# A change to a kernel

A Trainium2 kernel in raw Bass. Each change is traced through the code before it is run; then its result is given, and at the end why.

## The inputs

From the reference program:

~~~python
D_MODEL = 1024
BATCH = 1
SEQ = 512
DEPTH = 1
HEAD_DIM = 64
DSA_HEADS = 8
DSA_LATENT = 128
IDX_HEADS = 8
IDX_DIM = 32
DSA_TOPK_MAX = 256
NSA_HEADS = 8
NSA_KV_HEADS = 2
NSA_GROUP = NSA_HEADS // NSA_KV_HEADS
CMP_LEN = 32
CMP_STRIDE = 16
CMP_HIDDEN = 128
SLC_LEN = 64
SLC_TOPN = 16
WINDOW = 512
FORCE_BONUS = 1e6
Q_BLOCK = 128
D_FF = 4 * D_MODEL
RMS_EPS = 1e-6
NEG_INF = -1e30
WIDTH_A = DSA_HEADS * HEAD_DIM
WIDTH_B = NSA_HEADS * HEAD_DIM
NSA_KV_W = NSA_KV_HEADS * HEAD_DIM
COL_SIZES = (WIDTH_A, DSA_LATENT, IDX_HEADS * IDX_DIM, IDX_DIM, IDX_HEADS,
             WIDTH_B, 6 * NSA_KV_W, 3 * NSA_HEADS, 2 * D_MODEL)
D_IN = WIDTH_A + DSA_LATENT + IDX_HEADS * IDX_DIM + IDX_DIM + IDX_HEADS + WIDTH_B + 6 * NSA_KV_W + 3 * NSA_HEADS + 2 * D_MODEL
kernel_name = "hybrid_dsa_nsa_gated_block"
_drawn_inputs = setup_inputs
def setup_inputs(seed: int = 0) -> dict:
    key = jax.random.key(seed)
    ks = jax.random.split(key, 24)
    f32 = jnp.float32
    L, dh = DEPTH, HEAD_DIM
    def nrm(k, shape, scale):
        return jax.random.normal(k, shape, f32) * scale
    def gain(k, n):
        return 1.0 + 0.05 * jax.random.normal(k, (DEPTH, n), f32)
    return {
        "x": nrm(ks[0], (BATCH, SEQ, D_MODEL), 1.0),
        "g_mix": gain(ks[1], D_MODEL),
        "w_in": nrm(ks[2], (L, D_MODEL, D_IN), D_MODEL ** -0.5),
        "g_q_a": gain(ks[3], dh),
        "g_k_a": gain(ks[4], dh),
        "g_lat_a": gain(ks[5], DSA_LATENT),
        "w_uk_a": nrm(ks[6], (L, DSA_LATENT, dh), DSA_LATENT ** -0.5),
        "w_uv_a": nrm(ks[7], (L, DSA_LATENT, dh), DSA_LATENT ** -0.5),
        "g_q_b": gain(ks[8], dh),
        "g_kc_b": gain(ks[9], dh),
        "g_ks_b": gain(ks[10], dh),
        "g_kw_b": gain(ks[11], dh),
        "pe_cmp_b": nrm(ks[12], (L, CMP_LEN, dh), 0.1),
        "phi_k1_b": nrm(ks[13], (L, CMP_LEN * dh, CMP_HIDDEN), (CMP_LEN * dh) ** -0.5),
        "phi_k2_b": nrm(ks[14], (L, CMP_HIDDEN, dh), CMP_HIDDEN ** -0.5),
        "phi_v1_b": nrm(ks[15], (L, CMP_LEN * dh, CMP_HIDDEN), (CMP_LEN * dh) ** -0.5),
        "phi_v2_b": nrm(ks[16], (L, CMP_HIDDEN, dh), CMP_HIDDEN ** -0.5),
        "w_up_a": nrm(ks[17], (L, WIDTH_A, D_MODEL), WIDTH_A ** -0.5),
        "w_up_b": nrm(ks[18], (L, WIDTH_B, D_MODEL), WIDTH_B ** -0.5),
        "w_out": nrm(ks[19], (L, D_MODEL, D_MODEL), D_MODEL ** -0.5),
        "g_mlp": gain(ks[20], D_MODEL),
        "w_ff1": nrm(ks[21], (L, D_MODEL, D_FF), D_MODEL ** -0.5),
        "w_ff2": nrm(ks[22], (L, D_FF, D_MODEL), D_FF ** -0.5),
    }
def setup_inputs(seed=0):
    import zlib
    import numpy as np
    out = dict(_drawn_inputs(seed))
    spreads = {}
    factors = {'g_q_a': 5.941,
     'g_k_a': 7.701,
     'g_lat_a': 3.301,
     'g_q_b': 8.0,
     'g_kc_b': 23.464,
     'g_ks_b': 8.0,
     'g_kw_b': 8.0,
     'pe_cmp_b': 3.113}
    for name, (base, spread) in spreads.items():
        noise = np.random.default_rng([zlib.crc32(name.encode()), seed]).standard_normal(out[name].shape)
        drawn = base * np.exp(spread * noise) if base else spread * noise
        out[name] = __import__('jax').numpy.asarray(drawn.astype(out[name].dtype))
    for name, factor in factors.items():
        out[name] = (out[name] * factor).astype(out[name].dtype)
    return out
~~~

## The kernel

This version passes the check below. Parts that the changes do not touch are left out, as marked.

~~~python
from contextlib import ExitStack
import concourse.bass as bass
from concourse import mybir
F32 = mybir.dt.float32
F32R = mybir.dt.float32r
ALU = mybir.AluOpType
ACT = mybir.ActivationFunctionType
AX = mybir.AxisListType
P = 128
BANK = 512
SLC_LEN, SLC_TOPN, WINDOW, TOPK_MAX = 64, 16, 512, 256
CMP_LEN, CMP_STRIDE = 32, 16
EPS = 1e-6
# ... lines 14 to 21 stand in the diff
    def __init__(self):
        self.uses = [0] * 8
        self.at = {}
    def use(self, key, bank):
        self.uses[bank] += 1
        self.at[key] = (bank, self.uses[bank])
    def __getitem__(self, key):
        return self.at[key]
def hybrid_layer(nc, x, g_mix, w_in, g_q_a, g_k_a, g_lat_a, w_uk_a, w_uv_a, g_q_b, g_kc_b, g_ks_b, g_kw_b,
                 pe_cmp_b, phi_k1_b, phi_k2_b, phi_v1_b, phi_v2_b, w_up_a, w_up_b, w_out, g_mlp, w_ff1, w_ff2,
                 out):
    _, S, D = x.shape
    DH = g_q_a.shape[1]
    LAT = g_lat_a.shape[1]
    WA, WB = w_up_a.shape[1], w_up_b.shape[1]
    H = WA // DH
    KH = 2
    G = H // KH
    IH, ID = 8, 32
    FF = w_ff1.shape[2]
    HID = phi_k1_b.shape[2]
    TT = S // P
    KT = D // P
    NCMP = (S - CMP_LEN) // CMP_STRIDE + 1
    CP = NCMP + 1
# ... lines 47 to 49 left out
    KVW = KH * DH
    Q_A = 0
    IDX = WA
# ... lines 53 to 60 stand in the diff
    w_out_k = ktiles(w_out[0])
# ... lines 62 to 75 stand in the diff
            if i % 4 == 0:
# ... lines 77 to 87 left out
    SLC, WIN, DSA = range(3)
# ... lines 89 to 92 left out
    def step(*what):
        script.append(what)
    atoms = [(t, k) for t, tile in enumerate(tiles) for k in range(tile[4])]
# ... lines 96 to 102 stand in the diff
            next_atom += 1
            p = tiles[t][3]
# ... lines 105 to 115 stand in the diff
            late.setdefault(s0 + i, []).append((kind, tt))
        late.setdefault(2 * TT * H + PV_LAG + 2 + tt, []).append(("oT", 1, tt))
    for u in range(NU + PV_LAG):
# ... lines 119 to 124 left out
        for what in late.pop(u, []):
# ... lines 126 to 133 stand in the diff
            step("pv", u - PV_LAG)
# ... lines 135 to 147 left out
    bank = Banks()
    bank.use("gains", 0)
    for tt in range(TT):
        for hf in range(2):
            bank.use(("hT", tt, hf), 2 * tt + hf)
    def use_set(prefix, s, count=4):
        for i in range(count):
            bank.use((*prefix, i), 4 * s + i % 4)
# ... lines 156 to 162 stand in the diff
        bank.use(("cmpT", i), 4 + (1 + i) % 4)
    for g in range(KH):
# ... lines 165 to 182 stand in the diff
        bank.use(key, rings[ring][turn[ring] % 2])
        turn[ring] += 1
    for kind, *a in script:
        if kind == "qk":
            use_ring("S", ("S", a[0]))
# ... lines 188 to 194 stand in the diff
        elif kind == "pv" and a[0] % H == 0:
# ... lines 196 to 200 left out
    for tt in range(TT):
        for hf in range(2):
# ... lines 203 to 207 left out
        for _ in range(FF // P // 8 - 1):
            bank.use(("ff1 later", b), b)
    for b in range(8):
# ... lines 211 to 217 stand in the diff
        released[tile[3]] = ("full", ("tile", t))
# ... lines 219 to 222 left out
    with ExitStack() as ctx:
        def sem(name):
            return ctx.enter_context(nc.semaphore(name))
        psum = ctx.enter_context(nc.psum_tensor("psum", [P, 8, BANK], F32))
        base = (nc.sbuf_base + 511) // 512 * 512
        names = set()
        def place(name, shape, at, dt=F32):
            assert name not in names
            names.add(name)
            return nc.alloc_sbuf_tensor_at(name, shape, dt, offset=base + at)
        K = 1024
        stage = place("stage", [P, 2, 2048], 0)
        w_hi = place("w_hi", [P, 2, 2048], 16 * K, F32R)
        w_lo = place("w_lo", [P, 2, 2048], 32 * K, F32R)
        hT_hi = place("hT_hi", [P, KT, S], 48 * K, F32R)
        hT_lo = place("hT_lo", [P, KT, S], 64 * K, F32R)
# ... lines 239 to 247 left out
        R_GMIX, R_GMLP, R_LAT = 0, KT, 2 * KT
        R_QA, R_KA, R_QB, R_KS, R_KW, R_KC = range(2 * KT + 1, 2 * KT + 7)
# ... lines 250 to 255 left out
        q_scale = place_small("q_scale", [P, H])
# ... lines 257 to 261 left out
        xvar = place_small("xvar", [P, 2 * TT])
# ... lines 263 to 270 stand in the diff
        nvar = place_small("nvar", [P, at])
        nrstd = place_small("nrstd", [P, at])
# ... lines 273 to 277 left out
        gate_b = place_small("gate_b", [P, TT, 3 * H])
        cmp_max = place_small("cmp_max", [P, TT * H])
        cmp_sum = place_small("cmp_sum", [P, TT * H])
        kc = place_small("kc", [CP * KH, DH])
        kcT = place_small("kcT", [P, KH * CP])
        hid = place_small("hid", [P, 2, KH, NCMP])
        gel = place_small("gel", [P, 2, KH, NCMP])
        gel_k = place_small("gel_k", [P, KH, CP])
        phi2 = place_small("phi2", [P, 2, DH])
        w_ukv = place_small("w_ukv", [P, 2, DH])
        small = (small + 511) // 512 * 512
        hf = place("hf", [P, 2, BANK], small)
        Z = small + 4 * K
# ... lines 291 to 295 left out
        qbT = place("qbT", [P, H // 2, S], Z + 24 * K)
        p_kv2 = place("p_kv2", [P, TT, PROJ[C_KV2][1]], Z + 32 * K)
        p_q = place("p_q", [P, TT, H * DH], Z + 39 * K)
        cmp_dup = place("cmp_dup", [P, 2, TT, KH, 2, DH], Z + 47 * K)
        ks_dup = place("ks_dup", [P, TT, KH, 2, DH], Z + 55 * K)
        kw_dup = place("kw_dup", [P, TT, KH, 2, DH], Z + 59 * K)
        ka_dup = place("ka_dup", [P, TT, 2, DH], Z + 63 * K)
        ki_dup = place("ki_dup", [P, TT, G, ID], Z + 65 * K)
        qaT = place("qaT", [P, H // 2, S], Z + 67 * K)
        kaT = place("kaT", [P, S], Z + 75 * K)
        ksT = place("ksT", [P, KH, S], Z + 77 * K)
        kwT = place("kwT", [P, KH, S], Z + 81 * K)
# ... lines 308 to 311 left out
        score = place("score", [P, 9 * P], Z + 95 * K)
# ... lines 313 to 323 stand in the diff
        gel_v = place("gel_v", [P, KH, G, CP], Z + 15 * K)
        kc_dup = place("kc_dup", [CP * KH, 2, DH], Z + 38 * K + 512)
# ... lines 326 to 328 left out
        oT_hi = [place(f"oT_hi{m}", [P, 4, S], Z + k * K, F32R) for m, k in enumerate((67, 24))]
        oT_lo = [place(f"oT_lo{m}", [P, 4, S], Z + k * K, F32R) for m, k in enumerate((48, 77))]
# ... lines 331 to 355 left out
        h_lo_done = sem("h_lo_done")
# ... lines 357 to 363 stand in the diff
        score_masked = sem("score_masked")
# ... lines 365 to 370 stand in the diff
        cmp_exp = sem("cmp_exp")
# ... lines 372 to 384 left out
            def link(ins):
                count[0] += 1
                ins.then_inc(semaphore, 1)
                eng.wait_ge(semaphore, count[0])
            return link
        def wait_full(eng, key):
            b, n = bank[key]
            eng.wait_ge(bank_full[b], n)
            return psum[:, b, :]
        def wait_drained(eng, key):
            b, n = bank[key]
            eng.wait_ge(bank_drained[b], n)
        def drained(ins, key):
            ins.then_inc(bank_drained[bank[key][0]], 1)
# ... lines 399 to 495 left out
        def _(pool):
# ... lines 497 to 523 left out
            def rstd(name):
                i, cols = NORMS[name]
                rows = CP * KH if name == "kc" else P
                n = cols.stop - cols.start
                pool.wait_ge(norm_summed, i)
                nc.gpsimd.tensor_tensor(nrstd[0:rows, cols], nvar[0:rows, cols], neg_half[0:rows, 0:n], ALU.pow)\
                    .then_inc(norm_rstd, 1)
# ... lines 531 to 533 left out
            for t in range(2):
                for d in range(2):
                    nc.gpsimd.tensor_copy(cmp_dup[:, t, :, :, d, :],
                                          p_kv1[:, :, t * KVW:(t + 1) * KVW]
                                          .rearrange("p t (g d) -> p t g d", g=KH)).then_inc(ev["cmp_dup"], 1)
            rstd("ks")
            rstd("ka")
            for tt in range(1, TT):
                pool.wait_ge(index_added, IH * tt)
# ... lines 543 to 550 stand in the diff
        @block.scalar
        def _(se):
            link = chained(se, act_chain)
            def copy(dst, src, scale=1.0):
                return nc.scalar.activation(dst, src, ACT.Copy, scale=scale)
            def round_panel(p, part=None):
                se.wait_ge(stage_loaded[p % 2], 16 * (p // 2 + 1))
                if p >= 2:
                    wait_released(se, p - 2)
                cols, count = panel_part(p, part)
                copy(w_hi[:, p % 2, cols], stage[:, p % 2, cols]).then_inc(hi_done, count)
# ... lines 562 to 566 left out
            def squares(name, src, dst):
                i, _ = NORMS[name]
                if i >= 2:
                    se.wait_ge(norm_summed, i - 1)
                nc.scalar.activation(dst, src, ACT.Square).then_inc(norm_squared, 1)
            def drain_proj(c, dst):
                for tt in range(TT):
                    ps = wait_full(se, ("proj", c, tt))
                    drained(copy(dst[:, tt, :], ps[:, 0:PROJ[c][1]]), ("proj", c, tt))
            def drain_T(key, dst, gain=None):
                ps = wait_full(se, key)
                scale = 1.0 if gain is None else gains[:, gain:gain + 1]
                drained(copy(dst, ps[:, 0:dst.shape[1]], scale), key)
# ... lines 580 to 612 left out
            def relu_unit(u):
# ... lines 614 to 618 left out
                drained(nc.scalar.activation(relu[:, u % 2, 0:w], ps[:, 0:w], ACT.Relu), ("index", u))
            for u in range(len(INDEX_UNITS)):
                if u == 0:
                    for g in range(KH):
# ... lines 623 to 662 stand in the diff
                    w = (units[s][1] + 1) * P
# ... lines 664 to 667 left out
                elif kind == "pT" and drains_probT(a[0]) == "scalar":
# ... lines 669 to 673 left out
                    drained(copy(probT[:, u % 2, 0:w], ps[:, 0:w]), ("PT", u))
                elif kind == "qaT":
                    drain_tok(("qaT", a[0]), qaT, a[0], R_QA)
                elif kind == "cmpS":
                    tt, = a
                    se.wait_ge(cmp_soft_in, tt + 1)
                    nc.scalar.activation(cmp_e[:, tt, :, :], cmp_e[:, tt, :, :], ACT.Exp).then_inc(cmp_exp, 1)
                elif kind == "cmpPT":
# ... lines 682 to 687 stand in the diff
                        t = tile_at[("gate", m, i)]
# ... lines 689 to 693 left out
                elif kind == "tile":
                    t, k = a
                    what, m, i, _, nk, _ = tiles[t]
# ... lines 697 to 702 stand in the diff
# ... lines 703 to 740 left out
        def _(ve):
            link = chained(ve, dve_chain)
            tt_op = nc.vector.tensor_tensor
            def split_panel(p, part=None):
                cols, count = panel_part(p, part)
                ve.wait_ge(hi_done, PARTS * (p + 1) if part is None else PARTS * p + part + 1)
                tt_op(w_lo[:, p % 2, cols], stage[:, p % 2, cols], w_hi[:, p % 2, cols].bitcast(F32), ALU.subtract)\
                    .then_inc(split_done, count)
# ... lines 749 to 755 left out
            def drain_h(i, tt, key, row):
                for hfl in range(2):
# ... lines 758 to 762 left out
                    drained(tt_op(hf[:, j % 2, :].rearrange("p (k t) -> p k t", k=4), ps.rearrange("p (k t) -> p k t", k=4),
                                  g[:, :, None].to_broadcast([P, 4, P]), ALU.mult), (key, tt, hfl))
                for hfl in range(2):
                    j = i + hfl
                    ve.wait_ge(h_hi_done, j + 1)
                    tok = slice(tt * P, (tt + 1) * P)
# ... lines 769 to 785 stand in the diff
            drained(nc.vector.tensor_copy(gains[:, :], ps[:, 0:NG]), "gains")
            ve.wait_ge(bank_drained[b], 1)
            for tt in range(TT):
# ... lines 789 to 791 left out
                if tt == 1:
                    split_panel(0)
# ... lines 794 to 800 stand in the diff
                                         float(IH ** -0.5 * ID ** -0.5), None, ALU.mult))
            split_panel(3)
# ... lines 803 to 813 stand in the diff
            drained(nc.vector.tensor_copy(kv_a[:, :, :], ps.rearrange("p (t n) -> p t n", t=TT)), ("kv_a", 0))
            for i in range(4):
                t, g = divmod(i, KH)
                ps = wait_full(ve, ("cmpT", i))
                for par in range(2):
                    rows = slice(par * DH, (par + 1) * DH)
                    for v in range(2):
# ... lines 821 to 824 left out
                        if par and v:
# ... lines 826 to 832 stand in the diff
            for u, (tt, h) in enumerate(INDEX_UNITS):
# ... lines 834 to 838 left out
                else:
                    ve.wait_ge(index_added, u)
                    ins = nc.vector.scalar_tensor_tensor(out=dst, in0=relu[:, u % 2, 0:w], scalar=wi[:, tt, h:h + 1],
# ... lines 842 to 851 stand in the diff
                drained(nc.vector.tensor_copy(hid[:, t, :, :].rearrange("p g c -> p (g c)"), ps[:, 0:KH * NCMP]),
                        ("hidden", t))
                wait_drained(ve, ("hidden", t))
            link(tt_op(gel[:, :, :, :], hid[:, :, :, :], hid[:, :, :, :], ALU.mult))
            link(nc.vector.tensor_scalar(gel[:, :, :, :], gel[:, :, :, :], GELU_CUBE, 1.0, ALU.mult, ALU.add))
            tt_op(gel[:, :, :, :], gel[:, :, :, :], hid[:, :, :, :], ALU.mult).then_inc(ev["gelu_in"], 1)
            ve.wait_ge(ev["tanh"], 1)
            link(nc.vector.tensor_scalar(gel[:, :, :, :], gel[:, :, :, :], 1.0, 0.5, ALU.add, ALU.mult))
            ve.wait_ge(consts, CONSTS_ALL)
            link(tt_op(gel_k[:, :, 0:NCMP], gel[:, 0, :, :], hid[:, 0, :, :], ALU.mult))
# ... lines 862 to 902 stand in the diff
                    br, tt, h = units[s]
# ... lines 904 to 924 left out
                elif kind == "pT" and drains_probT(a[0]) == "vector":
                    u, = a
                    w = (units[u][1] + 1) * P
# ... lines 928 to 933 stand in the diff
                    for par in range(2):
                        ps = wait_full(ve, ("cmpS", tt, par))
                        drained(tt_op(e[:, par:H:2, :], ps[:, 0:H // 2 * CP].rearrange("p (h c) -> p h c", c=CP),
# ... lines 937 to 1038 left out
        def _(te):
            mm = nc.tensor.matmul
            def open_bank(key):
                b, n = bank[key]
                if n >= 2:
                    te.wait_ge(bank_drained[b], n - 1)
                return psum[:, b, :]
            def full(ins, key):
                ins.then_inc(bank_full[bank[key][0]], 1)
            def product(dst, a_h, a_l, b_h, b_l, start, stop):
                mm(dst, a_h, b_h, start=start, stop=False)
                mm(dst, a_h, b_l, start=False, stop=False)
                return mm(dst, a_l, b_h, start=False, stop=stop)
# ... lines 1052 to 1066 left out
            def transposes(key, blocks):
                dst = open_bank(key)
                for i, src in enumerate(blocks):
                    rows, cols = src.shape
                    last = nc.tensor.transpose(dst[0:cols, i * rows:(i + 1) * rows], src, ident[0:rows, 0:rows])
                full(last, key)
# ... lines 1073 to 1083 left out
            def proj(c, half):
                keys = [("proj", c, tt) for tt in range(TT)]
                natural_panel(2 * c + half, keys, [hT_hi[:, k, :] for k in range(KT)],
                              [hT_lo[:, k, :] for k in range(KT)], half)
# ... lines 1088 to 1091 left out
            te.wait_ge(ev["cn"], 1)
            transposes(("T_idx", 0), [p_idx[:, tt, 0:LAT] for tt in range(TT)])
            for i in range(2):
                transposes(("T_idx", 1 + i), [p_idx[:, tt, LAT + i * P:LAT + (i + 1) * P] for tt in range(TT)])
# ... lines 1096 to 1102 stand in the diff
            for tt in range(TT):
                last = mm(dst[:, tt * P:(tt + 1) * P], cT[:, tt * P:(tt + 1) * P],
                          w_ukv[:, :, :].rearrange("p a d -> p (a d)"), start=True, stop=True)
            full(last, ("kv_a", 0))
            te.wait_ge(ev["cmp_dup"], 4)
# ... lines 1108 to 1111 left out
            te.wait_ge(ev["ks_dup"], 1)
# ... lines 1113 to 1116 left out
            for u, (tt, h) in enumerate(INDEX_UNITS):
                rows = slice(h % 4 * ID, (h % 4 + 1) * ID)
# ... lines 1119 to 1131 stand in the diff
                    wait_drained(te, ("cmpT", KH * t + g))
                dst = open_bank(("hidden", t))
                for j in range(CMP_LEN // 2):
                    v = j // 8
# ... lines 1136 to 1173 stand in the diff
                    full(mm(open_bank(("S", s))[:, 0:w], q[rows, h // 2, tt * P:(tt + 1) * P], k,
# ... lines 1175 to 1179 left out
                elif kind == "pv":
                    u, = a
# ... lines 1182 to 1187 stand in the diff
                        v = {SLC: p_kv2[:, j, h // G * DH:(h // G + 1) * DH],
                             WIN: p_kv2[:, j, 2 * KVW + h // G * DH:2 * KVW + (h // G + 1) * DH],
                             DSA: kv_a[:, j, DH:2 * DH]}[br]
                        last = mm(dst, probT[:, u % 2, j * P:(j + 1) * P], v, start=j == 0, stop=j == tt)
                    if h == H - 1:
# ... lines 1193 to 1203 stand in the diff
                        for hh in range(H // 2):
                            cols = slice((2 * hh + par) // G * CP, (2 * hh + par) // G * CP + CP)
                            last = mm(dst[:, hh * CP:(hh + 1) * CP], qbT[rows, hh, tt * P:(tt + 1) * P],
# ... lines 1207 to 1212 left out
                                               for i in range(KH)])
# ... lines 1214 to 1219 stand in the diff
                                  vc_diag[:, i, :, :].rearrange("p i d -> p (i d)"), start=True, stop=True)
# ... lines 1221 to 1225 left out
                elif kind == "tile":
                    t, k = a
                    what, m, i, p, nk, c0 = tiles[t]
                    if what == "up" and i == 0 and k == 0:
                        for tt in range(TT):
                            wait_drained(te, ("oT", m, tt))
# ... lines 1232 to 1241 stand in the diff
                for half in range(2):
# ... lines 1243 to 1295 left out
def kernel(**inputs):
# ... lines 1297 to 1301 left out
    for name in _INS:
        a = np.ascontiguousarray(inputs[name])
        arrays[f"in_{name}"] = a
        args.append(nc.dram_tensor(f"in_{name}", a.shape, mybir.dt.from_np(a.dtype), kind="ExternalInput").ap())
# ... lines 1306 to 1309 left out
~~~

## The check

Each version is built for the chip and then run in the instruction-level simulator with its race detector on. The run must end, and the outputs must be finite and agree with the reference within bounds. A version can fail by a data race, a semaphore race, a deadlock, NaN or inf, wrong values, a read of memory that it has not written, or a refusal by the build. The simulator fills memory that was never written with NaN and refuses most reads of bytes that still belong to an earlier tile.

## Change 1, to the kernel above

~~~diff
--- before.py
+++ after.py
@@ -14,8 +14,9 @@
 MASKED = 1e33
 FUTURE = -3.0e38
 TAKEN = -3.4e38
-FILL = ((2, 2, 2, 1), (2, 2, 2, 1), (1, 1, 1, 0), (2, 2, 2, 2))
-TAIL = 6
+FILL = ((2, 2, 2, 2), (2, 2, 2, 2), (1, 1, 1, 2), (2, 2, 2, 2))
+SIGMOID_FILL = 10
+TAIL = 9
 PARTS = 4
 GELU_IN, GELU_CUBE = 0.7978845608028654, 0.044715
 class Banks:
@@ -53,8 +54,8 @@
     Q_B = IDX + LAT + IH * ID + ID + IH
     KV = Q_B + WB
     GATE_M = KV + 6 * KVW + 3 * H
-    C_IDX, C_KV1, C_KV2, C_QB, C_QA = range(5)
-    PROJ = [(IDX, Q_B - IDX), (KV, 3 * KVW), (KV + 3 * KVW, 3 * KVW + 3 * H), (Q_B, WB), (Q_A, WA)]
+    C_IDX, C_KV1, C_QB, C_KV2 = range(4)
+    PROJ = [(IDX, Q_B - IDX), (KV, 3 * KVW), (Q_B, WB), (KV + 3 * KVW, 3 * KVW + 3 * H)]
     def ktiles(w, n=None):
         return w.rearrange("(k p) n -> p k n", p=P)
     w_in_k, w_ff1_k, w_ff2_k = ktiles(w_in[0]), ktiles(w_ff1[0]), ktiles(w_ff2[0])
@@ -62,14 +63,18 @@
     panels = []
     for c0, n in PROJ:
         panels += [(w_in_k[:, 4 * hf:4 * hf + 4, c0:c0 + n], 4, n) for hf in range(2)]
-    TILE0 = len(panels)
     tiles = []
-    for m in (1, 0):
+    def gate_tiles(m):
         for i in range(KT):
             if i % 2 == 0:
                 c0 = GATE_M + m * D + i * P
                 panels.append((w_in_k[:, :, c0:c0 + 2 * P], KT, 2 * P))
             tiles.append(("gate", m, i, len(panels) - 1, KT, i % 2 * P))
+    gate_tiles(1)
+    for hf in range(2):
+        panels.append((w_in_k[:, :, Q_A + hf * 2 * P:Q_A + (hf + 1) * 2 * P], KT, 2 * P))
+        tiles += [("qa", hf, tt, len(panels) - 1, KT // 2, 0) for tt in range(TT)]
+    gate_tiles(0)
     for m in (1, 0):
         up_k = ktiles((w_up_a, w_up_b)[m][0])
         for i in range(KT):
@@ -96,7 +101,7 @@
     UP_A_ATOM = min(i for i, (t, _) in enumerate(atoms) if t == tile_at[("up", 0, 0)])
     next_atom = 0
     parts = []
-    def fill(n, until=UP_A_ATOM):
+    def fill(n, until=UP_A_ATOM, now=None):
         nonlocal next_atom
         for _ in range(min(n, until - next_atom)):
             t, k = atoms[next_atom]
@@ -105,11 +110,20 @@
             while any(part[0] <= p for part in parts):
                 step("split", *parts.pop(0))
             step("tile", t, k)
+            if now is None and parts and k % 2:
+                step("split", *parts.pop(0))
+            if tiles[t][0] == "qa" and k == tiles[t][4] - 1:
+                hf, tt = tiles[t][1:3]
+                late.setdefault(now + 1, []).append(("qa_sum", hf, tt))
+                late.setdefault(now + 3, []).append(("qa_scale", hf, tt))
+                if hf:
+                    late.setdefault(now + 4, []).append(("qaT", tt))
             if k == tiles[t][4] - 1 and (t + 1 == len(tiles) or tiles[t + 1][3] != p):
                 parts.extend((p + 2, i) for i in range(PARTS))
     SIGMOID_B = 2 * TT * H + 2
     rounds = [(tt, k) for tt in range(TT - 1, 0, -1) for k in range(TOPK // 8)]
-    late = {2 + 2 * tt: [("qaT", tt)] for tt in range(TT)}
+    late = {2: [("kc",)], 3: [("kw",)], 4: [("gate_b",)], 5: [("kw_dup",)],
+            7: [("kcT",), ("kwT", 0)], 8: [("kwT", 1)]}
     for tt in range(TT):
         s0 = (tt + 1) * H + PV_LAG + 1
         for i, kind in enumerate(("cmpS", "cmp_norm", "cmpPT", "cmpO")):
@@ -126,8 +140,8 @@
             step(*what)
         if u == SIGMOID_B:
             step("sigmoid", 1)
-            fill(8)
-        fill(FILL[min(u // (TT * H), 3)][u // H % TT])
+            fill(SIGMOID_FILL, now=u)
+        fill(FILL[min(u // (TT * H), 3)][u // H % TT], now=u)
         if parts:
             step("split", *parts.pop(0))
         if u >= PV_LAG:
@@ -156,7 +170,7 @@
     use_set(("proj", C_IDX), 0)
     use_set(("proj", C_KV1), 1)
     use_set(("T_idx",), 0)
-    use_set(("proj", C_KV2), 0)
+    use_set(("proj", C_QB), 0)
     INDEX_UNITS = [(tt, h) for tt in range(1, TT) for h in range(IH)]
     use_set(("kv_a",), 1, 1)
     for i in range(4):
@@ -165,18 +179,12 @@
         bank.use(("ksT", g), 4 + (5 + g) % 4)
     for u in range(len(INDEX_UNITS)):
         bank.use(("index", u), 4 + (7 + u) % 4)
-    use_set(("proj", C_QB), 1)
+    use_set(("proj", C_KV2), 1)
     bank.use("kaT", 0)
-    for g in range(KH):
-        bank.use(("kwT", g), 1 + g)
     for t in range(2):
-        bank.use(("hidden", t), (3 + t) % 4)
-    use_set(("proj", C_QA), 0)
-    for i in range(4):
-        bank.use(("qbT", i), 4 + i)
-    bank.use("kc", 4)
-    bank.use("vc", 5)
-    bank.use("kcT", 6)
+        bank.use(("hidden", t), 1 + t)
+    for tt in range(TT):
+        bank.use(("qbT", tt), (3 + tt) % 4)
     rings = {"O": (0, 1), "S": (2, 3), "PT": (4, 5), "tile": (6, 7)}
     turn = dict.fromkeys(rings, 0)
     def use_ring(ring, key):
@@ -188,7 +196,12 @@
         elif kind == "cmpS":
             for par in range(2):
                 use_ring("S", ("cmpS", a[0], par))
-        elif kind in ("cmpPT", "cmpO", "qaT", "oT"):
+        elif kind == "kc":
+            use_ring("S", "kc")
+            use_ring("S", "vc")
+        elif kind == "kcT":
+            use_ring("S", "kcT")
+        elif kind in ("kwT", "cmpPT", "cmpO", "qaT", "oT"):
             use_ring("S", (kind, *a))
         elif kind == "pT":
             use_ring("PT", ("PT", a[0]))
@@ -211,7 +224,7 @@
         bank.use(("y", b), b)
     released = {}
     halves = 0
-    for c in range(5):
+    for c in range(len(PROJ)):
         halves += 1
         released[2 * c], released[2 * c + 1] = ("half", halves), ("full", ("proj", c, 3))
     for t, tile in enumerate(tiles):
@@ -263,8 +276,9 @@
         xrstd = place_small("xrstd", [P, 2 * TT])
         NORMS = {}
         at = 0
-        for name, n in (("c", TT), ("ks", TT * KH), ("ka", TT), ("kw", TT * KH), ("qb", TT * H), ("kc", 1),
-                        ("qa", TT * H)):
+        sizes = [("c", TT), ("ks", TT * KH), ("ka", TT)] + [(f"qb{tt}", H) for tt in range(TT)]
+        sizes += [("kc", 1), ("kw", TT * KH)] + [(f"qa{hf}{tt}", H // 2) for hf in range(2) for tt in range(TT)]
+        for name, n in sizes:
             NORMS[name] = (len(NORMS) + 1, slice(at, at + n))
             at += n
         nss = place_small("nss", [P, at])
@@ -313,11 +327,12 @@
         prob = place("prob", [P, 3, S], Z + 100 * K)
         probT = place("probT", [P, 2, S], Z + 106 * K)
         square = place("square", [P, TT * H * DH], Z + 100 * K)
+        square_late = place("square_late", [P, S], Z + 110 * K)
         relu = place("relu", [P, 2, S], Z + 108 * K)
         o_a = place("o_a", [P, TT, H * DH], Z + 39 * K)
         cmp_e = place("cmp_e", [P, TT, H, CP], Z + 47 * K)
         cmp_pT = place("cmp_pT", [P, KH, S], Z + 51 * K)
-        phi1 = [place(f"phi1_{i}", [P, CMP_LEN // 2, HID], Z + at * K) for i, at in ((0, 67), (1, 39))]
+        phi1 = [place(f"phi1_{i}", [P, CMP_LEN // 2, HID], Z + at * K) for i, at in ((0, 67), (1, 24))]
         qiT = place("qiT", [P, 2, S], Z + 91 * K)
         kiT = place("kiT", [P, S], Z + 87 * K)
         vc_diag = place("vc_diag", [P, KH, G, DH], Z + 13 * K)
@@ -357,7 +372,7 @@
         norm_squared = sem("norm_squared")
         norm_summed = sem("norm_summed")
         norm_rstd = sem("norm_rstd")
-        ev_names = ["cn", "ki_dup", "cmp_dup", "ks_dup", "ka_dup", "kw_dup", "qb_n", "qa_n", "kc_dup", "gelu_in",
+        ev_names = ["cn", "ki_dup", "cmp_dup", "ks_dup", "ka_dup", "kw_dup", "kc_dup", "gelu_in",
                     "tanh", "gelu", "gate_exp", "gate_b"]
         ev = {n: sem("ev_" + n) for n in ev_names}
         index_added = sem("index_added")
@@ -365,6 +380,8 @@
         exp_done = sem("exp_done")
         pv_done = sem("pv_done")
         oT_hi_done = sem("oT_hi_done")
+        qb_scaled = sem("qb_scaled")
+        qa_scaled = sem("qa_scaled")
         sigmoids = sem("sigmoids")
         mixed = sem("mixed")
         cmp_soft_in = sem("cmp_soft_in")
@@ -543,8 +560,9 @@
                 diag = score[:, score_at[tt] + tt * P:score_at[tt] + (tt + 1) * P]
                 nc.gpsimd.affine_select(out=diag, in_=diag, compare_op=ALU.is_ge, fill=FUTURE, base=0,
                                         pattern=[[-1, P]], channel_multiplier=1).then_inc(score_masked, 1)
-            for name in ("kw", "qb", "kc", "qa"):
-                rstd(name)
+            for name in NORMS:
+                if name not in ("c", "ks", "ka"):
+                    rstd(name)
             for tt in range(TT):
                 rstd_of_x(TT + tt)
         CONSTS_ALL = 2 + 1 + 2 * H + 3 + 1
@@ -623,40 +641,27 @@
                         drain_T(("ksT", g), ksT[:, g, :], R_KS)
                 relu_unit(u)
             round_panel(7)
-            drain_proj(C_KV2, p_kv2)
-            for tt in range(TT):
-                wait_drained(se, ("proj", C_KV2, tt))
-            squares("kw", p_kv2[:, :, KVW:2 * KVW], square[:, 0:TT * KVW].rearrange("p (t n) -> p t n", t=TT))
-            nc.scalar.activation(gate_b[:, :, :], p_kv2[:, :, 3 * KVW:], ACT.Exp, scale=-1.0)\
-                .then_inc(ev["gate_exp"], 1)
+            for tt in range(TT):
+                ps = wait_full(se, ("proj", C_QB, tt))
+                drained(copy(p_q[:, tt, :], ps), ("proj", C_QB, tt))
+                i, _ = NORMS["ka"]
+                se.wait_ge(norm_summed, i)
+                wait_drained(se, ("proj", C_QB, tt))
+                nc.scalar.activation(square[:, tt * S:(tt + 1) * S], p_q[:, tt, :], ACT.Square)\
+                    .then_inc(norm_squared, 1)
             round_panel(8)
             drain_T("kaT", kaT[:, :], R_KA)
-            for g in range(KH):
-                drain_T(("kwT", g), kwT[:, g, :], R_KW)
             se.wait_ge(ev["gelu_in"], 1)
             nc.scalar.activation(gel[:, :, :, :], gel[:, :, :, :], ACT.Tanh, scale=GELU_IN).then_inc(ev["tanh"], 1)
-            round_panel(9)
-            drain_proj(C_QB, p_q)
-            for tt in range(TT):
-                wait_drained(se, ("proj", C_QB, tt))
-            pq = p_q[:, :, :].rearrange("p t n -> p (t n)")
-            squares("qb", pq, square[:, :])
-            round_panel(10)
-            for i in range(4):
-                drain_T(("qbT", i), qbT[:, i, :], R_QB)
-            wait_drained(se, "kc")
-            squares("kc", kc[:, :], square[0:CP * KH, 0:DH])
-            round_panel(11)
-            drain_proj(C_QA, p_q)
-            for tt in range(TT):
-                wait_drained(se, ("proj", C_QA, tt))
-            squares("qa", pq, square[:, :])
-            drain_T("kcT", kcT[:, :], R_KC)
             def drain_tok(key, dst, tt, gain=None):
                 n = dst.shape[1]
                 ps = wait_full(se, key)[:, 0:n * P].rearrange("p (k t) -> p k t", k=n)
                 scale = 1.0 if gain is None else gains[:, gain:gain + 1]
                 drained(copy(dst[:, :, tt * P:(tt + 1) * P], ps, scale), key)
+            for tt in range(TT):
+                drain_tok(("qbT", tt), qbT, tt, R_QB)
+            round_panel(9)
+            drain_proj(C_KV2, p_kv2)
             for kind, *a in script:
                 if kind == "qk":
                     s, = a
@@ -682,6 +687,19 @@
                     drain_tok(("cmpPT", a[0]), cmp_pT, a[0])
                 elif kind == "oT":
                     round_oT(se, copy, *a)
+                elif kind == "kc":
+                    wait_drained(se, "kc")
+                    squares("kc", kc[:, :], square_late[0:CP * KH, 0:DH])
+                elif kind == "kw":
+                    wait_drained(se, ("proj", C_KV2, TT - 1))
+                    squares("kw", p_kv2[:, :, KVW:2 * KVW], square_late[:, :].rearrange("p (t n) -> p t n", t=TT))
+                elif kind == "gate_b":
+                    nc.scalar.activation(gate_b[:, :, :], p_kv2[:, :, 3 * KVW:], ACT.Exp, scale=-1.0)\
+                        .then_inc(ev["gate_exp"], 1)
+                elif kind == "kcT":
+                    drain_T("kcT", kcT[:, :], R_KC)
+                elif kind == "kwT":
+                    drain_T(("kwT", a[0]), kwT[:, a[0], :], R_KW)
                 elif kind == "sigmoid":
                     m, = a
                     for i in range(KT):
@@ -697,6 +715,12 @@
                     if k == nk - 1 and what == "gate":
                         ps = wait_full(se, ("tile", t))
                         drained(copy(merge[m][i][:, :], ps), ("tile", t))
+                    elif k == nk - 1 and what == "qa":
+                        ps = wait_full(se, ("tile", t))
+                        q = p_q[:, i, m * 2 * P:(m + 1) * 2 * P]
+                        drained(copy(q, ps[:, 0:2 * P]), ("tile", t))
+                        wait_drained(se, ("tile", t))
+                        squares(f"qa{m}{i}", q, square_late[:, 0:2 * P])
                     elif k == nk - 1 and m == 0:
                         se.wait_ge(mixed, i + 1)
                         copy(mT_hi[:, i, :], merge[0][i][:, :]).then_inc(m_hi_done, 1)
@@ -769,17 +793,23 @@
                     tt_op(hT_lo[:, 4 * hfl:4 * hfl + 4, tok],
                           hf[:, j % 2, :].rearrange("p (k t) -> p k t", k=4),
                           hT_hi[:, 4 * hfl:4 * hfl + 4, tok].bitcast(F32), ALU.subtract).then_inc(h_lo_done, 1)
-            def norm(name, n, count, src=None):
+            def norm_sum(name, n, squared):
                 i, cols = NORMS[name]
-                rows = CP * KH if name == "kc" else P
+                rows = squared.shape[0]
                 ve.wait_ge(norm_squared, i)
-                link(nc.vector.tensor_reduce(nss[0:rows, cols],
-                                             square[0:rows, 0:count * n].rearrange("p (a n) -> p a n", n=n),
+                link(nc.vector.tensor_reduce(nss[0:rows, cols], squared.rearrange("p (a n) -> p a n", n=n),
                                              AX.X, ALU.add))
                 nc.vector.tensor_scalar(nvar[0:rows, cols], nss[0:rows, cols], 1.0 / n, EPS, ALU.mult, ALU.add)\
                     .then_inc(norm_summed, 1)
+            def rstd_of(name):
+                i, cols = NORMS[name]
                 ve.wait_ge(norm_rstd, i)
-                return nrstd[0:rows, cols]
+                return nrstd[0:CP * KH if name == "kc" else P, cols]
+            def scale_q(name, q, heads):
+                r = rstd_of(name)
+                link(tt_op(r, r, q_scale[:, heads], ALU.mult))
+                q3 = q.rearrange("p (h d) -> p h d", d=DH)
+                return tt_op(q3, q3, r[:, :, None].to_broadcast([P, q3.shape[1], DH]), ALU.mult)
             ve.wait_ge(consts, 2)
             b, _ = bank["gains"]
             ps = wait_full(ve, "gains")
@@ -794,7 +824,8 @@
             drain_h(2 * TT - 2, TT - 1, "hT", R_GMIX)
             split_panel(1)
             split_panel(2)
-            r = norm("c", LAT, TT)
+            norm_sum("c", LAT, square[:, 0:TT * LAT])
+            r = rstd_of("c")
             c = p_idx[:, :, 0:LAT]
             tt_op(c, c, r[:, :, None].to_broadcast([P, TT, LAT]), ALU.mult).then_inc(ev["cn"], 1)
             link(nc.vector.tensor_scalar(wi[:, :, :], p_idx[:, :, LAT + IH * ID + ID:],
@@ -803,11 +834,12 @@
             split_panel(4)
             split_panel(5)
             def scale_dup(name, dst, src):
-                r = norm(name, DH, TT * KH)
+                r = rstd_of(name)
                 r = r.rearrange("p (t g) -> p t g", g=KH)[:, :, :, None].to_broadcast([P, TT, KH, DH])
                 src = src.rearrange("p t (g d) -> p t g d", g=KH)
                 link(tt_op(dst[:, :, :, 0, :], src, r, ALU.mult))
                 tt_op(dst[:, :, :, 1, :], src, r, ALU.mult).then_inc(ev[name + "_dup"], 1)
+            norm_sum("ks", DH, square[:, 0:TT * KVW])
             scale_dup("ks", ks_dup, p_kv1[:, :, 2 * KVW:3 * KVW])
             split_panel(6)
             ps = wait_full(ve, ("kv_a", 0))
@@ -826,7 +858,8 @@
                             drained(ins, ("cmpT", i))
                         else:
                             link(ins)
-            r = norm("ka", DH, TT)
+            norm_sum("ka", DH, square[:, 0:TT * DH])
+            r = rstd_of("ka")
             r = r[:, :, None].to_broadcast([P, TT, DH])
             link(tt_op(ka_dup[:, :, 0, :], kv_a[:, :, 0:DH], r, ALU.mult))
             tt_op(ka_dup[:, :, 1, :], kv_a[:, :, 0:DH], r, ALU.mult).then_inc(ev["ka_dup"], 1)
@@ -842,10 +875,11 @@
                                                          in1=dst, op0=ALU.mult, op1=ALU.add)
                 ins.then_inc(index_added, 1)
             split_panel(7)
-            scale_dup("kw", kw_dup, p_kv2[:, :, KVW:2 * KVW])
-            ve.wait_ge(ev["gate_exp"], 1)
-            link(nc.vector.tensor_scalar(gate_b[:, :, :], gate_b[:, :, :], 1.0, None, ALU.add))
-            nc.vector.reciprocal(gate_b[:, :, :], gate_b[:, :, :]).then_inc(ev["gate_b"], 1)
+            for tt in range(TT + 1):
+                if tt < TT:
+                    norm_sum(f"qb{tt}", DH, square[:, tt * S:(tt + 1) * S])
+                if tt:
+                    scale_q(f"qb{tt - 1}", p_q[:, tt - 1, :], slice(0, H)).then_inc(qb_scaled, 1)
             split_panel(8)
             for t in range(2):
                 ps = wait_full(ve, ("hidden", t))
@@ -862,41 +896,12 @@
             tt_op(gel_v[:, :, :, 0:NCMP], gel[:, 1, :, None, :].to_broadcast([P, KH, G, NCMP]),
                   hid[:, 1, :, None, :].to_broadcast([P, KH, G, NCMP]), ALU.mult).then_inc(ev["gelu"], 1)
             split_panel(9)
-            def scale_q(name):
-                r = norm(name, DH, TT * H)
-                r3 = r.rearrange("p (t h) -> p t h", h=H)
-                link(tt_op(r3, r3, q_scale[:, None, :].to_broadcast([P, TT, H]), ALU.mult))
-                q3 = p_q[:, :, :].rearrange("p t (h d) -> p (t h) d", d=DH)
-                tt_op(q3, q3, r[:, :, None].to_broadcast([P, TT * H, DH]), ALU.mult).then_inc(ev[name + "_n"], 1)
-            scale_q("qb")
-            split_panel(10)
-            ps = wait_full(ve, "kc")
-            drained(nc.vector.tensor_copy(kc[:, :], ps[0:CP * KH, 0:DH]), "kc")
-            ps = wait_full(ve, "vc")
-            for i in range(G):
-                rows = slice(i * CP, (i + 1) * CP)
-                ins = nc.vector.tensor_copy(vc_diag[rows, :, i, :],
-                                            ps[rows, 0:KH * DH].rearrange("p (g d) -> p g d", g=KH))
-                if i == G - 1:
-                    drained(ins, "vc")
-                else:
-                    link(ins)
-            r = norm("kc", DH, 1)
-            for d in range(2):
-                ins = nc.vector.tensor_scalar(kc_dup[:, d, :], kc[:, :], r, None, ALU.mult)
-                if d:
-                    ins.then_inc(ev["kc_dup"], 1)
-                else:
-                    link(ins)
-            split_panel(11)
-            scale_q("qa")
             def split_merged(i):
                 ve.wait_ge(m_hi_done, i + 1)
                 tt_op(mT_lo[i][:, :], merge[0][i][:, :], mT_hi[:, i, :].bitcast(F32), ALU.subtract).then_inc(m_lo_done, 1)
             gates = gate_b[:, :, :].rearrange("p t (h b) -> p t h b", b=3)
             cs3 = cmp_sum[:, :].rearrange("p (t h) -> p t h", h=H)
             ve.wait_ge(score_masked, TT - 1)
-            ve.wait_ge(ev["gate_b"], 1)
             for kind, *a in script:
                 if kind == "qk":
                     s, = a
@@ -928,6 +933,36 @@
                     ps = wait_full(ve, ("PT", u))
                     wait_pv(ve, u - 2)
                     drained(nc.vector.tensor_copy(probT[:, u % 2, 0:w], ps[:, 0:w]), ("PT", u))
+                elif kind == "kc":
+                    ps = wait_full(ve, "kc")
+                    drained(nc.vector.tensor_copy(kc[:, :], ps[0:CP * KH, 0:DH]), "kc")
+                    ps = wait_full(ve, "vc")
+                    for i in range(G):
+                        rows = slice(i * CP, (i + 1) * CP)
+                        ins = nc.vector.tensor_copy(vc_diag[rows, :, i, :],
+                                                    ps[rows, 0:KH * DH].rearrange("p (g d) -> p g d", g=KH))
+                        if i == G - 1:
+                            drained(ins, "vc")
+                        else:
+                            link(ins)
+                elif kind == "kw":
+                    norm_sum("kc", DH, square_late[0:CP * KH, 0:DH])
+                    norm_sum("kw", DH, square_late[:, :])
+                elif kind == "gate_b":
+                    ve.wait_ge(ev["gate_exp"], 1)
+                    link(nc.vector.tensor_scalar(gate_b[:, :, :], gate_b[:, :, :], 1.0, None, ALU.add))
+                    link(nc.vector.reciprocal(gate_b[:, :, :], gate_b[:, :, :]))
+                elif kind == "kw_dup":
+                    scale_dup("kw", kw_dup, p_kv2[:, :, KVW:2 * KVW])
+                    r = rstd_of("kc")
+                    link(nc.vector.tensor_scalar(kc_dup[:, 0, :], kc[:, :], r, None, ALU.mult))
+                    nc.vector.tensor_scalar(kc_dup[:, 1, :], kc[:, :], r, None, ALU.mult).then_inc(ev["kc_dup"], 1)
+                elif kind == "qa_sum":
+                    norm_sum("qa%d%d" % (a[0], a[1]), DH, square_late[:, 0:2 * P])
+                elif kind == "qa_scale":
+                    hf_, tt = a
+                    scale_q(f"qa{hf_}{tt}", p_q[:, tt, hf_ * 2 * P:(hf_ + 1) * 2 * P],
+                            slice(hf_ * H // 2, (hf_ + 1) * H // 2)).then_inc(qa_scaled, 1)
                 elif kind == "cmpS":
                     tt, = a
                     e = cmp_e[:, tt, :, :]
@@ -1096,7 +1131,7 @@
             te.wait_ge(ev["ki_dup"], 1)
             transposes(("T_idx", 3), [ki_dup[:, tt, :, :].rearrange("p r d -> p (r d)") for tt in range(TT)])
             proj(C_KV1, 1)
-            proj(C_KV2, 0)
+            proj(C_QB, 0)
             te.wait_ge(small_loaded, 16 * 4)
             wait_drained(te, ("T_idx", 0))
             dst = open_bank(("kv_a", 0))
@@ -1119,13 +1154,10 @@
                 dst = open_bank(("index", u))
                 full(mm(dst[:, 0:(tt + 1) * P], qiT[rows, h // 4, tt * P:(tt + 1) * P], kiT[rows, 0:(tt + 1) * P],
                         start=True, stop=True), ("index", u))
-            proj(C_KV2, 1)
-            proj(C_QB, 0)
+            proj(C_QB, 1)
+            proj(C_KV2, 0)
             te.wait_ge(ev["ka_dup"], 1)
             transposes("kaT", [ka_dup[:, tt, :, :].rearrange("p r d -> p (r d)") for tt in range(TT)])
-            te.wait_ge(ev["kw_dup"], 1)
-            for g in range(KH):
-                transposes(("kwT", g), [kw_dup[:, tt, g, :, :].rearrange("p r d -> p (r d)") for tt in range(TT)])
             te.wait_ge(phi1_loaded, 32)
             for t in range(2):
                 for g in range(KH):
@@ -1136,38 +1168,24 @@
                     src = cmp_in[:, t, v, :, :].rearrange("p g (c j) -> p g c j", j=8)[:, :, v:v + NCMP, j % 8]
                     last = mm(dst[:, 0:KH * NCMP], phi1[t][:, j, :], src, start=j == 0, stop=j == CMP_LEN // 2 - 1)
                 full(last, ("hidden", t))
-            proj(C_QB, 1)
-            proj(C_QA, 0)
-            te.wait_ge(ev["qb_n"], 1)
-            for i in range(4):
-                transposes(("qbT", i), [p_q[:, tt, i * P:(i + 1) * P] for tt in range(TT)])
-            te.wait_ge(ev["gelu"], 1)
-            full(mm(open_bank("kc")[0:CP * KH, 0:DH], gel_k[:, :, :].rearrange("p g c -> p (g c)"), phi2[:, 0, :],
-                    start=True, stop=True), "kc")
-            dst = open_bank("vc")
-            for g in range(KH):
-                last = mm(dst[:, g * DH:(g + 1) * DH], gel_v[:, g, :, :].rearrange("p r c -> p (r c)"),
-                          phi2[:, 1, :], start=True, stop=True)
-            full(last, "vc")
-            proj(C_QA, 1)
-            te.wait_ge(ev["kc_dup"], 1)
-            transposes("kcT", [kc_dup[:, :, :].rearrange("p r d -> p (r d)")])
-            wait_drained(te, "kcT")
-            for i in range(4):
-                wait_drained(te, ("qbT", i))
+            for tt in range(TT):
+                te.wait_ge(qb_scaled, tt + 1)
+                transposes(("qbT", tt), [p_q[:, tt, i * P:(i + 1) * P] for i in range(4)])
+            proj(C_KV2, 1)
             wait_drained(te, "kaT")
-            wait_drained(te, "vc")
             keysT = {SLC: ksT, WIN: kwT}
             for g_ in range(KH):
                 wait_drained(te, ("ksT", g_))
-                wait_drained(te, ("kwT", g_))
             for kind, *a in script:
                 if kind == "qk":
                     s, = a
                     br, tt, h = units[s]
                     w = (tt + 1) * P
-                    if br == DSA and h == 0:
-                        wait_drained(te, ("qaT", tt))
+                    if h == 0 and br != WIN:
+                        wait_drained(te, ("qaT" if br == DSA else "qbT", tt))
+                    if s == TT * H:
+                        for i in range(KH):
+                            wait_drained(te, ("kwT", i))
                     rows = slice(h % 2 * DH, (h % 2 + 1) * DH)
                     q = qaT if br == DSA else qbT
                     k = kaT[rows, 0:w] if br == DSA else keysT[br][rows, h // G, 0:w]
@@ -1182,6 +1200,8 @@
                     br, tt, h = units[u]
                     if h == 0:
                         open_bank(("O", u // H))
+                        if br == SLC:
+                            wait_drained(te, ("proj", C_KV2, tt))
                     wait_drained(te, ("PT", u))
                     dst = psum[:, bank[("O", u // H)][0], h * DH:(h + 1) * DH]
                     for j in range(tt + 1):
@@ -1193,11 +1213,29 @@
                         full(last, ("O", u // H))
                     else:
                         last.then_inc(pv_done, 1)
+                elif kind == "kc":
+                    te.wait_ge(ev["gelu"], 1)
+                    full(mm(open_bank("kc")[0:CP * KH, 0:DH], gel_k[:, :, :].rearrange("p g c -> p (g c)"),
+                            phi2[:, 0, :], start=True, stop=True), "kc")
+                    dst = open_bank("vc")
+                    for i in range(KH):
+                        last = mm(dst[:, i * DH:(i + 1) * DH], gel_v[:, i, :, :].rearrange("p r c -> p (r c)"),
+                                  phi2[:, 1, :], start=True, stop=True)
+                    full(last, "vc")
+                elif kind == "kcT":
+                    te.wait_ge(ev["kc_dup"], 1)
+                    transposes("kcT", [kc_dup[:, :, :].rearrange("p r d -> p (r d)")])
+                elif kind == "kwT":
+                    te.wait_ge(ev["kw_dup"], 1)
+                    transposes(("kwT", a[0]), [kw_dup[:, tt, a[0], :, :].rearrange("p r d -> p (r d)")
+                                               for tt in range(TT)])
                 elif kind == "qaT":
-                    te.wait_ge(ev["qa_n"], 1)
+                    te.wait_ge(qa_scaled, TT + a[0] + 1)
                     transposes(("qaT", a[0]), [p_q[:, a[0], i * P:(i + 1) * P] for i in range(4)])
                 elif kind == "cmpS":
                     tt, = a
+                    if tt == 0:
+                        wait_drained(te, "kcT")
                     for par in range(2):
                         rows = slice(par * DH, (par + 1) * DH)
                         dst = open_bank(("cmpS", tt, par))
@@ -1214,6 +1252,7 @@
                 elif kind == "cmpO":
                     tt, = a
                     wait_drained(te, ("cmpPT", tt))
+                    wait_drained(te, "vc")
                     dst = open_bank(("cmpO", tt))
                     for i in range(KH):
                         last = mm(dst[:, i * G * DH:(i + 1) * G * DH], cmp_pT[:, i, tt * P:(tt + 1) * P],
@@ -1232,10 +1271,17 @@
                     te.wait_ge(split_done, PARTS * (p + 1))
                     dst = open_bank(("tile", t)) if k == 0 else psum[:, bank[("tile", t)][0], :]
                     n = panels[p][2]
-                    cols = slice(k * n + c0, k * n + c0 + P)
-                    b_hi, b_lo = (hT_hi, hT_lo) if what == "gate" else (oT_hi[m], oT_lo[m])
-                    last = product(dst, w_hi[:, p % 2, cols], w_lo[:, p % 2, cols], b_hi[:, k, :], b_lo[:, k, :],
-                                   start=k == 0, stop=k == nk - 1)
+                    if what == "qa":
+                        tok = slice(i * P, (i + 1) * P)
+                        for kk in (2 * k, 2 * k + 1):
+                            cols = slice(kk * n, (kk + 1) * n)
+                            last = product(dst[:, 0:n], hT_hi[:, kk, tok], hT_lo[:, kk, tok], w_hi[:, p % 2, cols],
+                                           w_lo[:, p % 2, cols], start=kk == 0, stop=kk == KT - 1)
+                    else:
+                        cols = slice(k * n + c0, k * n + c0 + P)
+                        b_hi, b_lo = (hT_hi, hT_lo) if what == "gate" else (oT_hi[m], oT_lo[m])
+                        last = product(dst, w_hi[:, p % 2, cols], w_lo[:, p % 2, cols], b_hi[:, k, :],
+                                       b_lo[:, k, :], start=k == 0, stop=k == nk - 1)
                     if k == nk - 1:
                         full(last, ("tile", t))
             for n in range(2):
~~~

### Trace

1. Diff, in order.
   - FILL, SIGMOID_FILL and TAIL are re-tuned.
   - PROJ shrinks to four entries (IDX, KV1, QB, KV2). The A queries become eight "qa" tiles between `gate_tiles(1)` and `gate_tiles(0)`.
   - `fill` takes `now` and schedules qa_sum, qa_scale and qaT. kc, kw, gate_b, kw_dup, kcT and kwT move into `late`.
   - Banks are re-keyed, with kc, vc, kcT and kwT on the S ring.
   - NORMS is split per token tile.
   - `square_late` is new at Z+110K, and `phi1_1` moves from Z+39K to Z+24K.
   - Semaphores `qb_scaled` and `qa_scaled` replace `qb_n` and `qa_n`. Pool iterates over NORMS.
   - Scalar, vector and tensor streams are reordered to match.

2. Panels. PROJ owns panels 0-7, with QB on 4 and 5 and KV2 on 6 and 7. Tensor uses them as QB0, QB1, KV2 0, KV2 1, which matches `released[2*c]` with halves counted 1 to 4. A qa panel is 8*256 = 2048 elements, the stage slot size. Panels 8 and 9 are rounded and split before the script, and `fill` then queues p+2 after panel 8. The earlier code had 10 and 11 in that place, so the shift is consistent.

3. Banks before the script.
   - Bank 0: QB, kaT, qbT1.
   - Bank 1: QB, hidden0, qbT2.
   - Bank 2: QB, hidden1, qbT3.
   - Bank 3: QB, qbT0.
   - Banks 4-7: index, then KV2.
   
   Tensor opens kaT, hidden 0 and 1, then qbT 0..3. This is the `use` order in each bank, and each `open_bank` waits for the previous drain.

4. Does the pre-script part deadlock?
   - Scalar: round 7 (needs panel 5 released, QB full), QB drains and squares, round 8 (needs KV2 half 0), kaT, tanh, qbT drains, round 9 (needs KV2 full), KV2 drains.
   - Tensor: QB1, KV2 0, kaT, hidden, qbT, KV2 1.
   - Vector: split 7, qb loop, split 8, hidden and gelu, split 9.
   
   KV2 0 needs split 6, issued before `kv_a`, and the index banks drained. Tanh needs hidden, which vector reaches after split 8, whose rounding precedes tanh. KV2 1 needs split 7, done early. No cycle is found.

5. Norm numbering: c 1, ks 2, ka 3, qb0..3 4..7, kc 8, kw 9, qa00..03 10..13, qa10..13 14..17. Vector sums in exactly that order; `norm_sum("kc"...)` precedes `norm_sum("kw"...)`. Pool follows NORMS order, and its index masks (waits up to 24 on `index_added`) need only work vector finishes before qb. Scalar squares follow the same order.

6. `square` for qb: four slices of 512 fill Z+100..108K. Could scalar overwrite ka squares still being read? `se.wait_ge(norm_summed, i)` with i = 3 prevents it. `prob` reuses the bytes later: scalar first drains qbT 3, whose transposes waited `qb_scaled` 4, after every qb sum.

7. `square_late` covers Z+110..112K, which is `relu[:, 1]`; `probT` ends at 110K. The kc square waits `norm_summed` 7, set by vector after all index reads. kw waits 8 and qa00 waits 9, so each overwrite follows the previous read. Widths are 512/64 = 8 columns for kw, 256/64 = 4 for qa, and 1 for kc. Lines 308-311 and 326-328 are left out, so another occupant cannot be excluded.

8. `phi1_1` occupies 8 KiB at Z+24..32K, exactly qbT. Scalar writes qbT only after a transpose issued behind both hidden groups; the Trainium skill's TensorE page says matmuls complete in program order, so the reads are over. The load's own wait and any earlier occupant of Z+24K stand in left-out lines. The old place now holds `p_q`, written before hidden, so the move separates them.

9. `q_scale` is now read by `scale_q("qb0")` ahead of `ve.wait_ge(consts, CONSTS_ALL)`, where formerly it came after. Is the write ordered? The writer is left out. `rstd_of` waits for Pool's fourth `norm_rstd`. If Pool writes `q_scale` with the other constants before its norms, completion of that later Pool operation covers it: each core takes its share of instructions in order, and a completion needs all eight. The printed lines show no contrary writer.

10. qa timing. Gate B has 64 atoms, taken by FILL 2 over u = 0..31. The qa tiles have four atoms each and end at u = 33, 35, ..., 47. Sums come at 34..48, scales at 36..50. qaT comes for hf = 1 at 45, 47, 49, 51. DSA starts at unit 64, well after. `qa_scaled` reaches TT+tt+1 exactly when half 1 of tt is scaled, matching tensor's wait. The next tile's square at +2 follows the sum at +1.

11. qa product: k = 0..3 covers kk = 0..7, start at 0 and stop at 7, output [128, 256] inside one bank. Weight columns are kk*256 to (kk+1)*256. The destination `p_q[:, i, m*256:(m+1)*256]` and the q_scale slices 0:4 and 4:8 agree. Old qb contents were transposed before the script, and tensor's later full proves it. `o_a` aliases `p_q`, but its DSA writes follow the qaT reads.

12. Early script. kc at 2 takes two S slots. Tensor needs the two previous scores drained, the same demand cmpS makes with its two banks. Vector drains kc and vc; scalar squares kc. kw at 3 sums kc and kw; kw_dup at 5 makes `kc_dup`; kcT and kwT follow at 7 and 8. Each waiter sits at a later step than its producer.

13. Removed waits. vc is now awaited in cmpO, kcT at cmpS 0, kwT at `s == TT * H`, qbT at h == 0 of SLC, and KV2 tile tt before SLC's PV. Since tt ascends, all j <= tt are covered. The kw square waits only for KV2 tile 3, but the earlier copies were issued on the same strict-FIFO scalar queue. `gate_b` is now chained on vector, its shown reader.

14. Fill budget: atoms before UP_A are 64+32+64+32 = 192. Phases give 64+64+40, plus 10, totalling 178, and the remainder falls to the last steps and tail. Gate A ends near u = 85, and B's up atoms begin after oT B. A `None` value of `now` never meets a qa tile.

15. Weighing: no printed line yields a failure. The riskiest new access is the earlier `q_scale` read, closed by `ve.wait_ge(norm_rstd, i)` if Pool is the writer. Next is the phi1 load into Z+24K, whose guard is not printed. The forecast is that the version passes, with a data race as the residual risk.

Verdict before the run: it passes the check (chance of passing: 77 in 100).

### Result

The version passed the check.

## Why change 1 passed

A near version deadlocked:

~~~text
DeadlockException: Deadlock detected!
simulate(): machine quiescent with 31 timeline(s) still parked — deadlock:
  core 0 I-1878: parked on SemWait { wait: SyncWait { sync_type: semaphore, id: 138, ant_name: Some("norm_squared"), wait_mode: sem_ge_imm, wait_value: Some(8), wait_reg: None }, receive_overhead_ns: 7 }
  core 0 I-205: parked on SemWait { wait: SyncWait { sync_type: semaphore, id: 119, ant_name: Some("split_done"), wait_mode: sem_ge_imm, wait_value: Some(44), wait_reg: None }, receive_overhead_ns: 0 }
[cut]
~~~

From that version to this one:

~~~diff
--- before.py
+++ after.py
@@ -123,5 +123,5 @@
     SIGMOID_B = 2 * TT * H + 2
     rounds = [(tt, k) for tt in range(TT - 1, 0, -1) for k in range(TOPK // 8)]
-    late = {2: [("kc",)], 3: [("kw",)], 4: [("gate_b",)], 5: [("kc_dup",), ("kw_dup",)],
+    late = {2: [("kc",)], 3: [("kw",)], 4: [("gate_b",)], 5: [("kw_dup",)],
             7: [("kcT",), ("kwT", 0)], 8: [("kwT", 1)]}
     for tt in range(TT):
@@ -278,5 +278,5 @@
         at = 0
         sizes = [("c", TT), ("ks", TT * KH), ("ka", TT)] + [(f"qb{tt}", H) for tt in range(TT)]
-        sizes += [("kw", TT * KH), ("kc", 1)] + [(f"qa{hf}{tt}", H // 2) for hf in range(2) for tt in range(TT)]
+        sizes += [("kc", 1), ("kw", TT * KH)] + [(f"qa{hf}{tt}", H // 2) for hf in range(2) for tt in range(TT)]
         for name, n in sizes:
             NORMS[name] = (len(NORMS) + 1, slice(at, at + n))
@@ -947,4 +947,5 @@
                             link(ins)
                 elif kind == "kw":
+                    norm_sum("kc", DH, square_late[0:CP * KH, 0:DH])
                     norm_sum("kw", DH, square_late[:, :])
                 elif kind == "gate_b":
@@ -952,6 +953,4 @@
                     link(nc.vector.tensor_scalar(gate_b[:, :, :], gate_b[:, :, :], 1.0, None, ALU.add))
                     link(nc.vector.reciprocal(gate_b[:, :, :], gate_b[:, :, :]))
-                elif kind == "kc_dup":
-                    norm_sum("kc", DH, square_late[0:CP * KH, 0:DH])
                 elif kind == "kw_dup":
                     scale_dup("kw", kw_dup, p_kv2[:, :, KVW:2 * KVW])
~~~

It holds because the shared norm counters are numbered in the order in which the script takes the norms. `sizes` lists `("kc", 1)` before `kw`, so kc is norm 8 and kw is norm 9. Scalar's `squares` runs `se.wait_ge(norm_summed, i - 1)`. At step 2 the kc square needs `norm_summed` 7, which qb3's sum supplies. At step 3 the kw square needs 8, supplied by the new `norm_sum("kc", DH, square_late[0:CP * KH, 0:DH])`, which vector runs before the kw sum. The same wait keeps the kw square from overwriting `square_late` before kc is read.

The near version made kw norm 8 and kc norm 9, while the script still put kc at 2 and kw at 3. Scalar's kc square then waited for `norm_summed` 8, the kw sum. Vector's kw sum waited for `norm_squared` 8, but scalar had made only seven squares and could not pass its wait. The message prints that vector wait: `norm_squared`, value 8. The scalar half is not in the cut message; it follows from the code. `split_done` 44 is 4 * 11, the splits through panel 10. Its waiter is not printed, and it is likely a follower of the stalled vector queue.

The rule comes from the code: a counter wait for norm i must not stand ahead of the work that produces it.

On a chip. No chip run of this version is shown, and a pass in the simulator leaves that open.

The trace in hindsight. The forecast was right. Step 5 decided it: kc 8, kw 9, sums and squares in that order. Step 7 adds the buffer reuse behind waits 7, 8 and 9.

Step 12 is false: "Each waiter sits at a later step than its producer." Scalar's wait for kc's drain meets a vector copy of the same step 2, its kw square at step 3 needs the kc sum of step 3, and vector's `gate_exp` wait meets scalar's step 4. Order inside a step across engines carries these.

Steps 8, 9 and 11 rested on left-out lines: the phi1 load guard, the `q_scale` writer and the `o_a` writes. The pass settles them for the simulator only.

To carry over. When norms that share numbered square and sum counters are moved into a script, compare each engine's script order with the numbering, including waits met within one step, and confirm that a shared scratch is summed before the next square.
